# A change to a kernel

A Trainium2 kernel in raw Bass. Each change is traced through the code before it is run; then its result is given, and at the end why.

## The inputs

From the reference program:

~~~python
D_MODEL = 1024
BATCH = 1
SEQ = 512
DEPTH = 2
MIX_WIDTH = D_MODEL
ATTN_HEAD_DIM = 128
ATTN_HEADS = (MIX_WIDTH // 2) // ATTN_HEAD_DIM
ATTN_WIDTH = ATTN_HEADS * ATTN_HEAD_DIM
IDX_HEADS = 8
IDX_HEAD_DIM = 64
TOPK_MAX = 256
LRU_WIDTH = MIX_WIDTH - ATTN_WIDTH
LRU_BLOCKS = 8
LRU_BLOCK = LRU_WIDTH // LRU_BLOCKS
CONV_WIDTH = 4
LRU_C = 8.0
D_FF = 4 * D_MODEL
ROPE_THETA = 10000.0
Q_BLOCK = 128
LN_EPS = 1e-5
N_MOD = 6
SPLIT_SIZES = (ATTN_WIDTH, ATTN_WIDTH, ATTN_WIDTH,
               IDX_HEADS * IDX_HEAD_DIM, IDX_HEAD_DIM, IDX_HEADS,
               LRU_WIDTH, LRU_WIDTH)
IN_COLS = sum(SPLIT_SIZES)
kernel_name = "hymba_dsa_rglru_deepnorm_adaln"
~~~

The reference program's inputs, by name, type and shape:

~~~text
x: float32 [1, 512, 1024]
c: float32 [1, 1024]
positions: int32 [1, 512]
w_mod: float32 [2, 1024, 6144]
b_mod: float32 [2, 6144]
w_in: float32 [2, 1024, 3144]
conv_w: float32 [2, 4, 512]
conv_b: float32 [2, 512]
w_gate_a: float32 [2, 8, 64, 64]
b_gate_a: float32 [2, 512]
w_gate_x: float32 [2, 8, 64, 64]
b_gate_x: float32 [2, 512]
lru_lambda: float32 [2, 512]
g_attn_out: float32 [2, 512]
g_lru_out: float32 [2, 512]
w_out: float32 [2, 1024, 1024]
ln1_g: float32 [2, 1024]
ln1_b: float32 [2, 1024]
w_up: float32 [2, 1024, 4096]
w_down: float32 [2, 4096, 1024]
ln2_g: float32 [2, 1024]
ln2_b: float32 [2, 1024]
~~~

## The kernel

This version passes the check below. Parts that the changes do not touch are left out, as marked.

~~~python
import numpy as np
import concourse.bass as bass
from concourse import mybir
from contextlib import ExitStack
F32 = mybir.dt.float32
F32R = mybir.dt.float32r
I32 = mybir.dt.int32
ALU = mybir.AluOpType
ACT = mybir.ActivationFunctionType
AX_X = mybir.AxisListType.X
P = 128
DEPTH, D, T, DFF = 2, 1024, 512, 4096
DK = D // P
TT = T // P
HEADS, DH = 4, 128
IDX_HEADS, IDX_DH = 8, 64
TOPK = min(256, T // 4)
AW = HEADS * DH
LW = D - AW
LT = LW // P
# ... lines 21 to 31 left out
for _name, _n in (("q", AW), ("k", AW), ("v", AW), ("qi", IDX_HEADS * IDX_DH), ("kiwi", IDX_DH + IDX_HEADS),
# ... lines 33 to 35 left out
KIWI = IDX_DH + IDX_HEADS
PRE = ["qi", "xr", "v", "k", "q", "yg", "out0", "out1"]
# ... lines 38 to 49 left out
for _name, _n in (("b_mod", 6 * DK), ("conv_w", CONV * LT), ("conv_b", LT), ("b_gate_a", LT), ("b_gate_x", LT),
                  ("lru_lambda", LT), ("g_attn_out", HEADS), ("g_lru_out", LT), ("ln1_g", DK), ("ln1_b", DK),
# ... lines 52 to 62 left out
UNITS = [(i, h) for i in range(TT) for h in range(HEADS)]
# ... lines 64 to 66 left out
IDX = [(i, h) for i in range(1, TT) for h in range(IDX_HEADS)]
_pre = {b: [n + str(b) for n in PRE[:6]] for b in range(4)}
for _b in (0, 1):
    _pre[_b] += [f"o{i}" for i in range(TT) if i % 2 == _b]
for _b in (2, 3):
    _pre[_b] += [f"pt{u}" for u in range(len(UNITS)) if u % 2 == _b - 2]
for _b in range(4):
    _pre[_b] += [f"out0{_b}"]
_pre[4] = (["kiwi", "wi"] + [f"vt{m}" for m in range(HEADS)] + [f"gr{m}" for m in range(LT)] +
           [f"s{u}" for u in range(2, 16, 3)] + ["lms", "lrb", "out10", "sums", "rb"])
_pre[5] = ([f"idx{u}" for u in range(0, len(IDX), 2)] + [f"gi{m}" for m in range(0, LT)] +
           [f"s{u}" for u in range(0, 16, 3)] + ["at0", "at2", "out11", "mb"])
_pre[6] = [f"idx{u}" for u in range(1, len(IDX), 2)] + [f"s{u}" for u in range(1, 16, 3)] + ["at1", "at3", "out12"]
_pre[7] = ["out13"]
_chunk = {b: [f"up0{b}", f"down0{b}"] for b in range(4)}
for _b in range(4):
    _chunk[4 + _b] = [f"up1{_b}", f"down1{_b}"]
_post = {b: [] for b in range(8)}
_post[4], _post[5] = ["sums_b", "rb_b"], ["mb_b"]
def uses_before(b, name, l, c=None):
    per = len(_pre[b]) + NC * len(_chunk[b]) + len(_post[b])
    if c is not None:
        return l * per + c * len(_chunk[b]) + (len(_pre[b]) + _chunk[b].index(name) + 1)
    if name in _post[b]:
# ... lines 91 to 97 stand in the diff
    if c is None:
        return l * GROUPS + PRE.index(name)
    return l * GROUPS + c * len(CHUNK) + (len(PRE) + CHUNK.index(name))
def bank_set(name):
    return 4 if name in ("out1", "up1", "down1") else 0
ACC_AT = {1: 0, 2: 2 * P, 3: 5 * P}
def trunk_kernel(nc, A, out):
    ctx = ExitStack()
    with ctx:
        top = [(nc.sbuf_base + 63) // 64 * 64]
        def place(nbytes):
            at = top[0]
            top[0] += (nbytes + 31) // 32 * 32
            assert top[0] <= nc.sbuf_usable_end, (top[0], nc.sbuf_usable_end)
            return at
        def sb(name, shape, dt=F32, at=None):
            n = 4 * int(np.prod(shape[1:]))
            return nc.alloc_sbuf_tensor_at(name, shape, dt, offset=place(n) if at is None else at)
        K2 = 4 * T
        x = sb("resid", [P, DK, T])
        a_at = place(16 * K2)
        a_hi = sb("a_hi", [P, DK, T], F32R, a_at)
        a_lo = sb("a_lo", [P, DK, T], F32R, a_at + 8 * K2)
        probs = sb("probs", [P, 3, T], F32, a_at)
        an_sq = sb("attn_squares", [P, T], F32, a_at + 3 * K2)
        an = sb("attn_tokens", [P, TT, AW], F32, a_at + 12 * K2)
        sq_l = sb("lru_sq", [P, LT, T], F32, a_at + 4 * K2)
        lru_hi = sb("lru_hi", [P, LT, T], F32R, a_at)
        lru_lo = sb("lru_lo", [P, LT, T], F32R, a_at + 8 * K2)
        ys = sb("y_out", [P, TT, D], F32, a_at)
        g_last = sb("g_last", [P, D], F32, a_at + 8 * K2)
        b_last = sb("b_last", [P, D], F32, a_at + 10 * K2)
        b_at = place(16 * K2)
        b_hi = sb("b_hi", [P, DK, T], F32R, b_at)
        b_lo = sb("b_lo", [P, DK, T], F32R, b_at + 8 * K2)
        qi = sb("qi_rot", [P, 4, T], F32, b_at)
        th = sb("lru_root", [P, LT, T], F32, b_at)
        attn_hi = sb("attn_hi", [P, HEADS, T], F32R, b_at)
        q = sb("q_rot", [P, HEADS, T], F32, b_at + 4 * K2)
        k = sb("k_rot", [P, HEADS, T], F32, b_at + 8 * K2)
        v = sb("v_tok", [P, TT, AW], F32, b_at + 12 * K2)
# ... lines 139 to 141 left out
        w_lo_at = place(8 * K2)
        w_lo = sb("w_lo", [P, PAIRS, 2, T], F32R, w_lo_at)
        kiwi_raw = sb("kiwi_raw", [P, DK, KIWI], F32, b_at + 12 * K2)
        kiwi_hi = sb("kiwi_hi", [P, DK, KIWI], F32R, b_at + 12 * K2 + 4 * DK * KIWI)
        kiwi_lo = sb("kiwi_lo", [P, DK, KIWI], F32R, b_at + 12 * K2 + 8 * DK * KIWI)
        mod_at = place(MR * 8 * DK * P)
        mod_raw = sb("mod_raw", [P, MR, DK, 2 * P], F32, mod_at)
        ki = sb("ki_twice", [P, T])
# ... lines 150 to 155 left out
        xc_at = place(4 * K2)
        xc = sb("xc", [P, LT, T], F32, xc_at)
        first_mod = [sb(f"first_mod{n}", [P, DK, 2 * P], F32, at) for n, at in enumerate(
            [mod_at, mod_at + 4 * K2, b_at + 8 * K2, b_at + 12 * K2, xr_at, xc_at, mod_at, mod_at + 4 * K2])]
        yg_at = place(4 * K2)
        yg = sb("gelu_gate", [P, LT, T], F32, yg_at)
        assert yg_at == xc_at + 4 * K2
        late_sum = sb("late_sums", [P, LATE_PAIRS * 2 * P], F32, xc_at)
        next_sum = sb("next_sums", [P, 2, 2 * P], F32, xr_at + 2 * K2)
        ang = sb("angles", [P, 4, T], F32, yg_at)
        cos_m, sin_m, cos_i, sin_i = (sb(n, [P, T]) for n in ("cos_m", "sin_m", "cos_i", "sin_i"))
        acc_at = place(4 * 9 * P)
        acc = sb("idx_acc", [P, 9 * P], F32, acc_at)
        mask = sb("mask", [P, 9 * P], F32R, acc_at)
        root_diag = sb("root_diag", [P, 2, P], F32, acc_at)
        first_rows = sb("first_rows", [P, 2, T], F32, acc_at)
        c_rows = sb("c_rows", [DK, P], F32, acc_at + 2 * K2)
        ln_s = sb("ln_s", [P, T], F32, acc_at)
        ln_q = sb("ln_q", [P, T], F32, acc_at + K2)
        causal = sb("causal", [P, TT * P])
        full_at = place(2 * K2)
        rel = sb("idx_rel", [P, 2, T], F32, full_at)
        probs_t = sb("probs_t", [P, 2, T], F32, full_at)
# ... lines 179 to 184 stand in the diff
        relu = sb("ff_relu", [P, 2, T], F32, rope_at)
        ffsq = sb("ff_square", [P, 2, T], F32, rope_at + 2 * K2)
        attn_lo = sb("attn_lo", [P, HEADS, T], F32R, rope_at)
        lru_a = sb("lru_a", [P, LT, T], F32, rope_at)
        pos = sb("positions_b", [P, T], I32, rope_at)
        turns_i = sb("turns_i", [P, T], I32, rope_at + K2)
        posf = sb("positions_f", [P, T], F32, rope_at + 2 * K2)
        stage = sb("vec_rows", [P, DEPTH, P], F32, w_lo_at + 6 * K2)
        blk = sb("gate_blocks", [P, 2, LT, P])
        vecs = sb("vecs", [P, DEPTH, P])
        vec = sb("vec", [P, NV])
        ident = sb("ident", [P, P])
        ones_d = sb("ones_d", [P, P])
        csil = sb("csil", [P, DK])
        csil_w = sb("csil_window", [P, DK, 2 * MOD_ROWS - 1])
        quad_rows = sb("quad_rows", [P, MOD_ROWS])
        csil_d = sb("csil_d", [P, DK])
        ones_w = sb("ones_window", [P, 2 * MOD_ROWS - 1])
        mods = sb("mods", [P, 6 * DK])
        modn = sb("modn", [P, MODS_NEXT])
        gains = sb("gains", [P, 8, DK])
        small = sb("small", [P, 4, 16])
        wi = sb("wi", [P, TT, IDX_HEADS])
# ... lines 208 to 214 left out
        attn_ss, mix_var, mix_root = small[:, 3, 0:TT], small[:, 3, TT:TT + 2 * TT], stat[:, 4:6, :].rearrange("p a t -> p (a t)")
        banks = [ctx.enter_context(nc.psum_tensor(f"bank{b}", [P, T], F32)) for b in range(8)]
        def sem(name):
            return ctx.enter_context(nc.semaphore(name))
        full_s = [sem(f"bank_full{b}") for b in range(8)]
        free_s = [sem(f"bank_free{b}") for b in range(8)]
        raw_in = [sem(f"raw_in{s}") for s in range(PAIRS)]
        kiwi_in, kiwi_hi_s, kiwi_lo_s = sem("kiwi_in"), sem("kiwi_hi_done"), sem("kiwi_lo_done")
        hi_split, lo_split = sem("hi_split"), sem("lo_split")
        pair_used = sem("pair_used")
        lo_turn = sem("lo_turn")
        mod_in = [sem(f"mod_in{s}") for s in range(MR)]
        first_mod_in = [sem(f"first_mod_in{n}") for n in range(NEXT_PAIRS)]
        mods_out = sem("mods_out")
        mod_used = sem("mod_used")
        mod_rows_s, mods_turned = sem("mod_rows_out"), sem("mods_turned")
        mod_sum, late_rows_s = sem("mod_sum"), sem("late_rows_summed")
        gate_in = sem("gate_in")
        xn_ready = sem("xn_ready")
        a_hi_s, a_lo_s = sem("a_hi_done"), sem("a_lo_done")
# ... lines 235 to 241 stand in the diff
        attn_max, mask_ready = sem("attn_max"), sem("mask_ready")
        attn_sq, root_diag_s = sem("attn_squared"), sem("root_roots_ready")
        lru_squared, lru_gated = sem("decay_squared"), sem("lru_input_gated")
        pv_done = sem("pv_done")
        sq_ready, sq_added = sem("squares_ready"), sem("squares_added")
        ln_sq_s, ln_q_s, ln_s_s = sem("ln_squared"), sem("ln_q_added"), sem("ln_s_added")
        var_done, root_done = sem("var_done"), sem("root_done")
        roots_ready = sem("roots_ready")
        loads_begun, turns_begun = sem("loads_begun"), sem("turns_begun")
        gains_ready, vec_ready = sem("gains_ready"), sem("vec_ready")
        dve_step = sem("dve_step")
        p_in_c, p_in_b, p_b, p_in_small, p_in_pos, p_const = sem("p_in_c"), sem("p_in_b_mod"), sem("p_b_mod_turned"), sem("p_in_small"), sem("p_in_pos"), sem("p_const")
        x_in = [sem(f"x_in{s}") for s in range(FIRST_STAGES)]
        p_c, x_turned = sem("p_c_turned"), sem("x_turned")
        first_rows_s, first_cols_s, first_gains = sem("first_rows_out"), sem("first_cols_turned"), sem("first_gains")
        p_pe, p_act, p_dve = sem("p_pe"), sem("p_act"), sem("p_dve")
        p_ang, p_sin = sem("p_angles"), sem("p_sines")
        y_turned = [sem(f"y_turned{b}") for b in range(8)]
        gb_in, y_centred, y_rooted, y_scaled, stored = (sem(n) for n in ("gb_in", "y_centred", "y_rooted", "y_scaled", "stored"))
# ... lines 261 to 267 left out
            def settle(self):
                if self.n:
                    self.eng.wait_ge(self.s, self.n)
# ... lines 271 to 282 left out
        def vcol(name, j=0, n=1, src=vec):
# ... lines 284 to 289 left out
        def by_head(ap):
            return ap.rearrange("p (h n) -> p h n", h=HEADS)
        def mix_hi(kk):
            return lru_hi[:, kk - HEADS, :] if kk >= HEADS else attn_hi[:, kk, :]
        def mix_lo(kk):
            return lru_lo[:, kk - HEADS, :] if kk >= HEADS else attn_lo[:, kk, :]
        def pair_views(name, p):
            return [(raw[:, p, :, :], w_hi[:, p, :, :], w_lo[:, p, :, :])]
        block = ctx.enter_context(nc.Block())
        def load_first_mod(eng, s, half):
            col = half * D + s * 2 * P
            eng.dma_start(first_mod[2 * s + half][:, :, :], A["w_mod"][0, :, col:col + 2 * P]
                          .rearrange("(k p) n -> p k n", p=P)).then_inc(first_mod_in[2 * s + half], 16)
        @block.sync
        def _(sp):
            def load_pair(src, l, name, p, c=None):
                g = group_at(name, l, c)
                sp.wait_ge(lo_split, g * PAIRS + (p + 1))
                sp.sem_inc(loads_begun, 1)
                sp.dma_start(raw[:, p, :, :], src).then_inc(raw_in[p], 16)
# ... lines 310 to 315 stand in the diff
                load_first_mod(sp, s, 0)
                if s == FIRST_STAGES - 1:
                    sp.wait_ge(mod_used, 2)
                load_first_mod(sp, s, 1)
                sp.dma_start(xs[:, :, s * 2 * P:(s + 1) * 2 * P], A["x"][0, :, s * 2 * P:(s + 1) * 2 * P]
                             .rearrange("(n p) d -> p n d", p=P)).then_inc(x_in[s], 16)
                load_in(0, "qi", s)
            def layer(l):
                for name in PRE[:6]:
# ... lines 325 to 330 stand in the diff
                        sp.sem_inc(loads_begun, 1)
                        sp.dma_start(kiwi_raw[:, :, :], A["w_in"][l, :, COL["kiwi"]:COL["kiwi"] + KIWI]
                                     .rearrange("(k p) n -> p k n", p=P)).then_inc(kiwi_in, 16)
                for j, name in enumerate(PRE[6:]):
                    for p in range(PAIRS):
                        row = OUT_ORDER[2 * p] * P
                        load_pair(A["w_out"][l, row:row + 2 * P, j * T:(j + 1) * T]
                                  .rearrange("(k p) n -> p k n", p=P), l, name, p)
                def chunk(l, c, last):
                    for j in range(2):
                        for p in range(PAIRS):
                            load_pair(A["w_up"][l, 2 * p * P:(2 * p + 2) * P, bass.ds(c * D + j * T, T)]
                                      .rearrange("(k p) n -> p k n", p=P), l, f"up{j}", p, c)
                    for j in range(2):
                        for p in range(PAIRS):
                            load_pair(A["w_down"][l, bass.ds(c * D + 2 * p * P, 2 * P), j * T:(j + 1) * T]
                                      .rearrange("(k p) n -> p k n", p=P), l, f"down{j}", p, c)
                chunks(sp, l, chunk)
            layers(sp, layer)
            sp.wait_ge(full_s[7], uses_before(7, "up13", DEPTH - 1, NC - 1) + 1)
            for dst, name in ((g_last, "ln2_g"), (b_last, "ln2_b")):
                sp.dma_start(dst[:, :], A[name][DEPTH - 1:DEPTH, :].broadcast_to([P, D])).then_inc(gb_in, 16)
            def store(n, half):
                sp.dma_start(out[0, n * P:(n + 1) * P, half * T:(half + 1) * T],
                             ys[:, n, half * T:(half + 1) * T]).then_inc(stored, 16)
            for n in range(TT):
                sp.wait_ge(y_left, n + 1)
                store(n, 0)
                sp.wait_ge(y_right, n + 1)
                store(RIGHT_ORDER[n], 1)
            sp.wait_ge(stored, 16 * 2 * TT)
        @block.gpsimd
        def _(pool):
# ... lines 364 to 377 left out
            def layer(l):
# ... lines 379 to 394 left out
                def gated(m):
                    pool.wait_ge(free_s[5], uses_before(5, f"gi{m}", l) + 1)
                    pool.wait_ge(conv_done, l * LT + (m + 1))
                    gp.tensor_tensor(xc[:, m, :], xc[:, m, :], gi[:, m, :], ALU.mult).then_inc(lru_gated, 1)
# ... lines 399 to 459 left out
        def _(pe):
            mm = nc.tensor.matmul
            def turn(dst, src, idn):
                return nc.tensor.transpose(dst, src, idn)
# ... lines 464 to 476 left out
            def first_half(s, half):
                pe.wait_ge(p_dve, 2)
                if s and half == 0:
                    pe.wait_ge(first_rows_s, s)
                pe.wait_ge(first_mod_in[2 * s + half], 16)
                for kk in range(DK):
                    at = kk % QUADS * QUAD
                    last = mm(banks[7][at:at + MOD_ROWS, half * 2 * P:(half + 1) * 2 * P],
                              csil_w[:, kk, MOD_ROWS - 1:2 * MOD_ROWS - 1], first_mod[2 * s + half][:, kk, :],
                              start=(half == 0 and kk < QUADS), stop=(half == 1 and kk >= DK - QUADS))
# ... lines 487 to 507 left out
            def late_rows(l):
# ... lines 509 to 511 left out
                for half in range(2):
                    for row in range(MOD_ROWS):
                        n, at = 2 * row + half, row % QUADS * QUAD
                        last = mm(banks[7][at:at + MOD_ROWS, half * 2 * P:(half + 1) * 2 * P],
                                  ones_w[:, MOD_ROWS - 1 - row:2 * MOD_ROWS - 1 - row], late_sum[:, n * 2 * P:(n + 1) * 2 * P],
                                  start=(half == 0 and row < QUADS), stop=(half == 1 and row >= MOD_ROWS - QUADS))
# ... lines 518 to 532 left out
            def group(name, l, hi, lo, ready, c=None, order=range(DK), mods_before=None, spaced=False, between=None):
# ... lines 534 to 543 left out
                for upto, steps in parts:
                    for n, (p, s, m) in enumerate(steps):
# ... lines 546 to 565 left out
                        elif p < PAIRS - 1 and s == 1 and m == 3:
# ... lines 567 to 589 left out
            def idx_scores(i, l, heads=range(IDX_HEADS)):
                pe.wait_ge(rope_done, l * 13 + 5)
# ... lines 592 to 594 left out
                for h in heads:
                    u = IDX.index((i, h))
                    b, rows = 5 + u % 2, slice(h % 2 * IDX_DH, (h % 2 + 1) * IDX_DH)
                    mm(banks[b][:, 0:(i + 1) * P], qi[rows, h // 2, i * P:(i + 1) * P],
                       ki[rows, 0:(i + 1) * P], start=True, stop=True).then_inc(full_s[b], 1)
            def spread(b, name, l, src):
                pe.wait_ge(free_s[b], uses_before(b, name, l))
                for t in range(TT):
                    last = mm(banks[b][:, t * P:(t + 1) * P], src[:, t:t + 1].broadcast_to([P, P]), ident[:, :], start=True, stop=True)
# ... lines 604 to 616 left out
            def last_norm(l, n):
                def add(col, src, first=False, stop=False):
                    for t in range(TT):
                        last = mm(banks[4][:, col + t:col + t + 1], src[:, t * P:(t + 1) * P], ones_d[:, 0:1],
# ... lines 621 to 640 left out
            def layer_norm(l, tail, n):
                def add(col, src, first=False, stop=False):
                    for t in range(TT):
                        last = mm(banks[4][:, col + t:col + t + 1], src[:, t * P:(t + 1) * P], ones_d[:, 0:1],
# ... lines 645 to 666 left out
            def layer(l):
# ... lines 668 to 674 left out
                if l == 0:
# ... lines 676 to 686 left out
                    group("qi", l, a_high, a_low, a_ready(l * 2 * DK), between={
# ... lines 688 to 691 left out
                else:
                    group("qi", l, a_high, a_low, a_ready(l * 2 * DK), between={HALF: lambda: late_mod(l, 0)})
                late_mod(l, 1)
                pe.wait_ge(kiwi_lo_s, l + 1)
                pe.wait_ge(free_s[4], uses_before(4, "kiwi", l))
                for kk in range(DK):
                    o = banks[4][0:KIWI, :]
                    mm(o, kiwi_hi[:, kk, :], a_hi[:, kk, :], start=(kk == 0), stop=False)
                    mm(o, kiwi_hi[:, kk, :], a_lo[:, kk, :], start=False, stop=False)
                    last = mm(o, kiwi_lo[:, kk, :], a_hi[:, kk, :], start=False, stop=(kk == DK - 1))
                last.then_inc(full_s[4], 1)
                def idx_pair(i, j):
                    return lambda: idx_scores(i, l, (2 * j, 2 * j + 1))
                def turn_v(m):
                    def run():
                        pe.wait_ge(free_s[m], uses_before(m, f"v{m}", l) + 1)
                        pe.wait_ge(free_s[4], uses_before(4, f"vt{m}", l))
                        for n in range(TT):
                            last = turn(banks[4][:, n * P:(n + 1) * P], ring[:, ring_of("v", m), n * P:(n + 1) * P], ident[:, :])
                        last.then_inc(full_s[4], 1)
                    return run
                def turn_wi():
                    pe.wait_ge(free_s[4], uses_before(4, "kiwi", l) + 1)
# ... lines 715 to 721 stand in the diff
                    **dict(zip((20, 23, 26, 29), (idx_pair(1, j) for j in range(IDX_HEADS // 2)))),
                    HALF - 1: turn_wi, HALF: lambda: turn_mods() if l else late_mod(l, 2)})
                late_mod(l, 3)
                group("v", l, a_high, a_low, nothing, between={
                    **{4 * j + 2: idx_pair(2, j) for j in range(IDX_HEADS // 2)},
                    **{HALF + 4 * j + 2: idx_pair(3, j) for j in range(IDX_HEADS // 2)}, HALF: lambda: late_mod(l, 4)})
                late_mod(l, 5)
                group("k", l, a_high, a_low, nothing, between={
                    **dict(zip((2, 6, 11, 15), map(turn_v, range(HEADS)))),
                    HALF + 1: lambda: late_mod(l, 6)})
                late_mod(l, 7)
                def gate_pair(m):
                    def run():
                        pe.wait_ge(gate_in, l * 64 + 64)
                        pe.wait_ge(conv_done, l * LT + (m + 1))
                        for g, (b, name) in enumerate(((4, f"gr{m}"), (5, f"gi{m}"))):
                            pe.wait_ge(free_s[b], uses_before(b, name, l))
                            mm(banks[b][:, :], blk[:, g, m, :], xc[:, m, :], start=True, stop=True).then_inc(full_s[b], 1)
                    return run
                group("q", l, a_high, a_low, nothing, between={
# ... lines 742 to 761 left out
                def values(u):
# ... lines 763 to 770 left out
                    last.then_inc(full_s[b] if h == HEADS - 1 else pv_done, 1)
# ... lines 772 to 778 left out
                pe.wait_ge(rope_done, l * 13 + 13)
# ... lines 780 to 792 left out
                def turn_tile(i):
                    def run():
# ... lines 795 to 797 left out
                        for h in range(HEADS):
# ... lines 799 to 830 left out
        def _(act):
            af = nc.scalar.activation
            act.dma_start(c_rows[:, :], A["c"].rearrange("b (t p) -> (b t) p", p=P)).then_inc(p_in_c, 16)
            def load_vector(name):
                at, n = VEC[name]
                src = A[name]
                if name == "conv_w":
                    src = src.rearrange("l j (t p) -> (j t) l p", p=P)
                else:
                    src = src.rearrange("l (t p) -> t l p", p=P)
                act.dma_start(stage[at:at + n, :, :], src).then_inc(p_in_b if name == "b_mod" else p_in_small, 16)
# ... lines 842 to 845 left out
            af(csil[:, :], banks[4][:, 0:DK], ACT.Sigmoid).then_inc(p_sin, 1)
# ... lines 847 to 850 left out
            af(vecs[:, 0, 0:6 * DK], banks[1][:, 0:6 * DK], ACT.Copy).then_inc(p_act, 1)
            def vectors_out():
                act.wait_ge(p_pe, 1)
                act.wait_ge(first_gains, 2)
                for l in range(DEPTH):
                    last = af(vecs[:, l, 0:NV], banks[3][:, l * P:l * P + NV], ACT.Copy)
                last.then_inc(p_act, 1)
            def lambdas():
                act.wait_ge(p_act, 2)
                at, n = VEC["lru_lambda"]
                af(spt[:, 0, :, :], vecs[:, :, at:at + n], ACT.Abs).then_inc(p_sin, 1)
                act.wait_ge(p_sin, 2)
                af(spt[:, 0, :, :], spt[:, 0, :, :], ACT.Exp, scale=-1.0).then_inc(p_sin, 1)
            def split_hi(name, l, p, c=None):
# ... lines 865 to 868 left out
                elif name == "qi":
                    act.wait_ge(full_s[7], uses_before(7, "out13", l))
                elif name == "up0":
# ... lines 872 to 877 left out
                for src, hi, _ in pair_views(name, p):
                    last = af(hi, src, ACT.Copy)
# ... lines 880 to 888 left out
            def first_stage(s):
# ... lines 890 to 892 left out
                af(first_rows[:, s % 2, :], banks[7][:, :], ACT.Copy).then_inc(first_rows_s, 1)
                split_hi("qi", 0, s)
                act.wait_ge(first_gains, 2 * s + 2)
                for kk in (2 * s, 2 * s + 1):
                    src, g, b = banks[5 + kk % 2][:, :], gains[:, 0, kk:kk + 1], gains[:, 1, kk:kk + 1]
                    act.wait_ge(x_turned, kk + 1)
                    act.wait_ge(a_lo_s, kk + 1)
                    af(full[:, kk % 2, :], src, ACT.Identity, bias=b, scale=g)
                    af(a_hi[:, kk, :], src, ACT.Identity, bias=b, scale=g).then_inc(a_hi_s, 1)
                if s == 0:
                    vectors_out()
                for kk in (2 * s, 2 * s + 1):
                    af(x[:, kk, :], banks[5 + kk % 2][:, :], ACT.Copy, scale=ALPHA).then_inc(x_scaled, 1)
# ... lines 906 to 923 left out
                af(stat[:, 2, :], stat[:, 2, :], ACT.Sqrt).then_inc(root_done, 1)
            def layer(l):
                if l == 0:
                    for s in range(FIRST_STAGES):
                        first_stage(s)
                        if s == 1:
                            lambdas()
                else:
                    act.wait_ge(gains_ready, l * 2 + 1)
                    for kk in range(DK):
                        a_tile(l, 0, kk)
                        if kk == 1:
                            split_hi("qi", l, 2)
                        if kk == 3:
                            split_hi("qi", l, 3)
                act.wait_ge(kiwi_in, 16 * (l + 1))
                af(kiwi_hi[:, :, :], kiwi_raw[:, :, :], ACT.Copy).then_inc(kiwi_hi_s, 1)
                if l == 0:
                    act.wait_ge(p_ang, 1)
                    for dst, src in ((sin_m, 0), (sin_i, 1), (cos_m, 2), (cos_i, 3)):
# ... lines 944 to 960 stand in the diff
                    af(dst, banks[m][:, :], ACT.Copy, scale=scale)
                    ring_free(name, m)
                    for at in range(0, P, 2 * half):
                        af(ring[at:at + half, r, :], banks[m][at + half:at + 2 * half, :], ACT.Copy, scale=scale)
# ... lines 965 to 988 stand in the diff
                           scale=vcol("conv_w", (CONV - 1) * LT + m))
                        af(xr[:, m, CONV - 1:], banks[m][:, :], ACT.Copy).then_inc(free_s[m], 1)
                def idx_relu(i, heads=range(IDX_HEADS)):
                    if (i, heads[0]) == IDX[0]:
                        act.wait_ge(a_lo_s, l * 2 * DK + (DK + 2))
                    for h in heads:
                        u = IDX.index((i, h))
                        b = 5 + u % 2
                        act.wait_ge(full_s[b], uses_before(b, f"idx{u}", l) + 1)
                        act.wait_ge(idx_acc, l * len(IDX) + (u + 1))
                        af(rel[:, u % 2, 0:(i + 1) * P], banks[b][:, 0:(i + 1) * P], ACT.Relu).then_inc(free_s[b], 1)
                if l:
                    act.wait_ge(late_rows_s, 1)
                    af(mod_rows[:, :], banks[7][:, :], ACT.Copy).then_inc(mod_rows_s, 1)
                split_hi("v", l, 0)
                act.wait_ge(full_s[4], uses_before(4, "wi", l) + 1)
                af(wi[:, :, :].rearrange("p t h -> p (t h)"), banks[4][:, 0:TT * IDX_HEADS], ACT.Copy,
                   scale=IDX_HEADS ** -0.5).then_inc(free_s[4], 1)
                def scale_some(n):
                    if l:
# ... lines 1009 to 1023 left out
                def v_out_first():
                    for m in range(HEADS):
                        ring_free("v", m)
                        act.wait_ge(full_s[m], uses_before(m, f"v{m}", l) + 1)
                        af(ring[:, ring_of("v", m), :], banks[m][:, :], ACT.Copy).then_inc(free_s[m], 1)
                def vt_out(m):
                    act.wait_ge(full_s[4], uses_before(4, f"vt{m}", l) + 1)
                    af(v[:, :, m * DH:(m + 1) * DH], banks[4][:, :].rearrange("p (t d) -> p t d", t=TT),
                       ACT.Copy).then_inc(free_s[4], 1)
# ... lines 1033 to 1043 left out
                def k_out():
                    for m in range(HEADS):
# ... lines 1046 to 1048 left out
                def q_out():
                    for m in range(HEADS):
# ... lines 1051 to 1074 left out
                act.wait_ge(rope_done, l * 13 + 13)
# ... lines 1076 to 1090 left out
                def probs_turned(u):
# ... lines 1092 to 1094 left out
                    if u >= 2:
                        i2, h2 = UNITS[u - 2]
                        if h2 == HEADS - 1:
# ... lines 1098 to 1101 left out
                    af(probs_t[:, u % 2, 0:n], banks[b][:, 0:n], ACT.Copy).then_inc(free_s[b], 1)
# ... lines 1103 to 1109 left out
                for u in range(len(UNITS)):
# ... lines 1111 to 1115 left out
                    if u in (7, 11, 15):
                        attn_squares(u // HEADS - 1)
                    if u in (6, 8, 10, 12):
                        m = u // 2 - 3
                        act.wait_ge(lru_out, l * LT + (m + 1))
                        af(sq_l[:, m, :], xc[:, m, :], ACT.Square).then_inc(sq_ready, 1)
# ... lines 1122 to 1124 left out
                def lru_high(m):
                    act.wait_ge(m_full, l * LT + (m + 2))
                    af(lru_hi[:, m, :], xc[:, m, :], ACT.Copy).then_inc(b_hi_s, 1)
                def attn_high(i):
                    b = 5 + i % 2
                    act.wait_ge(free_s[b], uses_before(b, f"at{i}", l) + 1)
                    af(attn_hi[:, :, i * P:(i + 1) * P], by_head(at_full[:, i % 2, :]), ACT.Copy).then_inc(b_hi_s, 1)
# ... lines 1132 to 1138 left out
                if l == 0:
                    act.wait_ge(mod_used, NEXT_PAIRS + LATE_PAIRS)
                    af(mod_rows[:, :], banks[7][:, :], ACT.Copy).then_inc(mod_rows_s, 1)
# ... lines 1142 to 1159 left out
                def chunk(l, c, last):
                    def hidden(j):
                        def hi(t):
# ... lines 1163 to 1165 left out
                            af(b_hi[:, t, :], ffsq[:, t % 2, :], ACT.Copy).then_inc(b_hi_s, 1)
# ... lines 1167 to 1182 left out
                    else:
                        base = l * 2 + 1
                        slot(l, "down1", lambda: ln_squares(l, base, range(4), "down0", c), c)
                        if l < DEPTH - 1:
                            split_hi("qi", l + 1, 0)
                            split_hi("qi", l + 1, 1)
# ... lines 1189 to 1199 left out
        def _(ve):
            v_ = nc.vector
            step = Chain(ve, dve_step)
            tt, ts, stt = v_.tensor_tensor, v_.tensor_scalar, v_.scalar_tensor_tensor
# ... lines 1204 to 1217 left out
            step(tt(quad_rows[:, :], ident[:, 0:MOD_ROWS], ident[:, QUAD:QUAD + MOD_ROWS], ALU.add))
            for j in range(2, QUADS):
                step.settle()
                step(tt(quad_rows[:, :], quad_rows[:, :], ident[:, j * QUAD:j * QUAD + MOD_ROWS], ALU.add))
            step.settle()
            ve.wait_ge(p_sin, 1)
            tt(csil[:, :], csil[:, :], banks[4][:, 0:DK], ALU.mult).then_inc(p_dve, 1)
# ... lines 1225 to 1228 left out
            def lambdas():
                ve.wait_ge(p_sin, 3)
# ... lines 1231 to 1237 left out
                step(tt(z, z, e, ALU.mult))
                step.settle()
                step(tt(z2, z, z, ALU.mult))
# ... lines 1241 to 1252 left out
            def next_gains(l_next, g_prev, b_prev):
                at, _ = VEC["b_mod"]
                step(tt(modn[:, :], modn[:, :], vecs[:, l_next, at:at + MODS_NEXT], ALU.add))
                step.settle()
                fold_gains(0, modn[:, 0:DK], modn[:, DK:2 * DK], g_prev, b_prev)
            def fold_gains(blk, shift, scale, g, b):
# ... lines 1259 to 1264 left out
                tt(B, B, shift, ALU.add).then_inc(gains_ready, 1)
# ... lines 1266 to 1304 left out
            def split_lo(name, l, p, c=None):
# ... lines 1306 to 1309 left out
                for src, hi, lo in pair_views(name, p):
                    last = tt(lo, src, hi.bitcast(F32), ALU.subtract)
                last.then_inc(lo_split, 1)
            def center(kk):
                step(tt(x[:, kk, :], x[:, kk, :], banks[5][:, :], ALU.subtract))
            def norm_tile(kk):
                step.settle()
                tt(x[:, kk, :], x[:, kk, :], banks[4][:, :], ALU.mult).then_inc(xn_ready, 1)
# ... lines 1318 to 1340 left out
            def a_lo_tile(l, blk, kk):
                ve.wait_ge(a_hi_s, l * 2 * DK + (blk * DK + kk + 1))
                tt(a_lo[:, kk, :], full[:, kk % 2, :], a_hi[:, kk, :].bitcast(F32), ALU.subtract).then_inc(a_lo_s, 1)
            def first_stage(s):
# ... lines 1345 to 1347 left out
                tt(gains[:, 1, 2 * s:2 * s + 2], banks[4][:, col:col + 2], vecs[:, 0, at + 2 * s:at + 2 * s + 2],
# ... lines 1349 to 1351 left out
                split_lo("qi", 0, s)
                for kk in (2 * s, 2 * s + 1):
                    a_lo_tile(0, 0, kk)
            def ln_stats(l, tail, n):
# ... lines 1356 to 1358 left out
                step(tt(stat[:, 2, :], stat[:, 0, :], stat[:, 0, :], ALU.mult))
                step.settle()
                step(tt(stat[:, 2, :], stat[:, 1, :], stat[:, 2, :], ALU.subtract))
# ... lines 1362 to 1374 left out
            def ln_sum(l, name, m, c=None):
# ... lines 1376 to 1379 left out
                else:
                    step.settle()
                    ins = tt(ln_s[:, :], ln_s[:, :], x[:, m, :], ALU.add)
# ... lines 1383 to 1394 left out
            def layer(l):
# ... lines 1396 to 1409 left out
                    angles_parts(TWO_PI[2:])
                    angles_folded()
                    first_stage(2)
                    lambdas()
                    layer_vectors()
                    first_stage(3)
                    ve.sem_inc(mods_out, 1)
                    ve.sem_inc(gains_ready, 1)
                    ve.wait_ge(p_const, 7)
                    step.restart()
                else:
                    norms(l, 0, lambda n: split_lo("qi", l, n + 2), (3, 5))
                    layer_vectors()
                ve.wait_ge(kiwi_hi_s, l + 1)
                tt(kiwi_lo[:, :, :], kiwi_raw[:, :, :], kiwi_hi[:, :, :].bitcast(F32), ALU.subtract).then_inc(kiwi_lo_s, 1)
                def rope(name, m, dst, cos, sin):
                    swapped = ring[:, ring_of(name, m), :]
                    ve.wait_ge(free_s[m], uses_before(m, f"{name}{m}", l) + 1)
                    step(tt(swapped, swapped, sin[:, :], ALU.mult))
                    step(tt(dst, dst, cos[:, :], ALU.mult))
# ... lines 1430 to 1440 stand in the diff
                    tt(qi[:, m, :], qi[:, m, :], swapped, ALU.add).then_inc(rope_done, 1)
                def qi_cosines():
                    if l == 0:
                        ve.wait_ge(p_sin, 7)
                    for m in range(4):
                        qi_cosine(m)
                def qi_sines():
                    for m in range(4):
# ... lines 1449 to 1460 stand in the diff
                    for h in heads:
                        u = IDX.index((i, h))
                        b = 5 + u % 2
                        n = (i + 1) * P
                        ve.wait_ge(free_s[b], uses_before(b, f"idx{u}", l) + 1)
                        if h:
                            ve.wait_ge(idx_acc, l * len(IDX) + (2 + u))
                        stt(acc_of(i), rel[:, u % 2, 0:n], wi[:, i, h:h + 1],
                            acc_of(i) if h else causal[:, (TT - 1 - i) * P:TT * P], ALU.mult, ALU.add).then_inc(idx_acc, 1)
                rounds = [0]
                per = TOPK // 8
                def topk(upto):
                    for r in range(rounds[0], upto):
                        i = 1 + r // per
                        if r % per == 0:
                            ve.wait_ge(idx_acc, l * len(IDX) + (2 + i * IDX_HEADS))
                            ve.sem_inc(dve_step, 1)
                            step.n += 1
                        step.settle()
                        step(v_.max(best[:, :], acc_of(i)))
# ... lines 1481 to 1491 left out
                def conv(m):
# ... lines 1493 to 1495 left out
                    for j in range(CONV - 1):
                        if j:
                            step.settle()
                        ins = stt(xc[:, m, :], xr[:, m, j:j + T], vcol("conv_w", j * LT + m), xc[:, m, :], ALU.mult, ALU.add)
# ... lines 1500 to 1503 left out
                def late_mods():
                    at, _ = VEC["b_mod"]
                    ve.wait_ge(mods_turned, l + 1)
                    tt(mods[:, MODS_NEXT:].rearrange("p (r t) -> p r t", t=TT),
# ... lines 1508 to 1547 left out
                def lru_scan(m):
# ... lines 1549 to 1551 left out
                    step(tt(th[:, m, :], th[:, m, :], xc[:, m, :], ALU.mult))
                    step.settle()
                    step(v_.tensor_tensor_scan(gi[:, m, :], lru_a[:, m, :], th[:, m, :], 0.0, ALU.mult, ALU.add))
                def lru_gelu(m):
                    step.settle()
                    ve.wait_ge(free_s[m], uses_before(m, f"yg{m}", l) + 1)
                    tt(xc[:, m, :], gi[:, m, :], yg[:, m, :], ALU.mult).then_inc(lru_out, 1)
                def k_out():
                    for m in range(HEADS):
                        rope("k", m, k[:, m, :], cos_m, sin_m)
                def q_out():
                    for m in range(HEADS):
# ... lines 1564 to 1586 left out
                def attn_tile(i):
                    b, us = i % 2, slice(i * HEADS, (i + 1) * HEADS)
                    for u in (i * HEADS + 2, i * HEADS + 3):
# ... lines 1590 to 1593 left out
                    tt(by_head(an[:, i, :]), by_head(banks[b][:, :]), rinv[:, us].unsqueeze(2).broadcast_to([P, HEADS, DH]),
                       ALU.mult).then_inc(free_s[b], 1)
                row_max(0)
                for u in range(len(UNITS)):
# ... lines 1598 to 1605 left out
                    if u in (9, 11, 13):
# ... lines 1607 to 1610 left out
                        tt(sq_l[:, 0, :], sq_l[:, 0, :], sq_l[:, m, :], ALU.add).then_inc(sq_added, 1)
                    if u in (6, 10, 14):
                        attn_tile((u - 6) // HEADS)
# ... lines 1614 to 1634 left out
                def lru_merge(m):
                    ve.wait_ge(full_s[4], uses_before(4, "lrb", l) + 1)
                    stt(xc[:, m, :], xc[:, m, :], vcol("g_lru_out", m), banks[4][:, :], ALU.mult, ALU.mult).then_inc(m_full, 1)
                def lru_low(m):
                    ve.wait_ge(b_hi_s, l * (5 * DK) + (m + 1))
                    tt(lru_lo[:, m, :], xc[:, m, :], lru_hi[:, m, :].bitcast(F32), ALU.subtract).then_inc(b_lo_s, 1)
                def attn_merge(i):
# ... lines 1642 to 1645 left out
                    tt(by_head(at_full[:, i % 2, :]), by_head(banks[b][:, :]),
                       vcol("g_attn_out", 0, HEADS).unsqueeze(2).broadcast_to([P, HEADS, P]), ALU.mult).then_inc(free_s[b], 1)
                def attn_low(i):
                    ve.wait_ge(b_hi_s, l * (5 * DK) + (LT + i + 1))
                    tt(attn_lo[:, :, i * P:(i + 1) * P], by_head(at_full[:, i % 2, :]),
# ... lines 1651 to 1693 left out
                def chunk(l, c, last):
                    def hidden(j):
                        b0 = l * (5 * DK) + c * DK + DK
                        def lo(t):
                            ve.wait_ge(b_hi_s, b0 + (t + 1))
                            tt(b_lo[:, t, :], ffsq[:, t % 2, :], b_hi[:, t, :].bitcast(F32), ALU.subtract).then_inc(b_lo_s, 1)
                        def run():
                            for m in range(4):
# ... lines 1702 to 1706 left out
                                tt(ffsq[:, t % 2, :], relu[:, t % 2, :], relu[:, t % 2, :], ALU.mult).then_inc(ff_sq, 1)
# ... lines 1708 to 1746 left out
                    else:
# ... lines 1748 to 1750 left out
                        if l < DEPTH - 1:
                            ve.wait_ge(mods_out, (l + 1) * (NC + 1) + 1)
                            next_gains(l + 1, vcol("ln2_g", 0, DK), vcol("ln2_b", 0, DK))
                            split_lo("qi", l + 1, 0)
                            split_lo("qi", l + 1, 1)
# ... lines 1756 to 1765 left out
            step(tt(stat[:, 2, :], stat[:, 0, :], stat[:, 0, :], ALU.mult))
            step.settle()
            step(tt(stat[:, 2, :], stat[:, 1, :], stat[:, 2, :], ALU.subtract))
# ... lines 1769 to 1777 left out
            def right_scale(k):
                n = RIGHT_ORDER[k]
                ve.wait_ge(y_centred, k + 1)
                tt(ys[:, n, T:2 * T], banks[4 + n][:, :], g_last[:, T:2 * T], ALU.mult).then_inc(y_scaled, 1)
# ... lines 1782 to 1797 left out
def rope_frequencies():
    out = np.zeros((P, 2), np.float32)
    for col, (dim, per) in enumerate(((DH, 64), (IDX_DH, 32))):
# ... lines 1801 to 1817 left out
~~~

## The check

Each version is built for the chip and then run in the instruction-level simulator with its race detector on. The run must end, and the outputs must be finite and agree with the reference within bounds. A version can fail by a data race, a semaphore race, a deadlock, NaN or inf, wrong values, a read of memory that it has not written, or a refusal by the build. The simulator fills memory that was never written with NaN and refuses most reads of bytes that still belong to an earlier tile.

## Change 1, to the kernel above

~~~diff
--- before.py
+++ after.py
@@ -91,7 +91,7 @@
         return l * per + (len(_pre[b]) + NC * len(_chunk[b]) + _post[b].index(name) + 1)
     return l * per + (_pre[b].index(name) + 1)
 RING = 4
-RING_TILES = [f"qi{m}" for m in range(4)] + ["kiwi", "kiwi_swapped"] + [n + str(m) for n in "vkq" for m in range(HEADS)]
+RING_TILES = [f"qi{m}" for m in range(4)] + [n + str(m) for n in "vkq" for m in range(HEADS)]
 def ring_of(name, m=""):
     return RING_TILES.index(f"{name}{m}") % RING
 def group_at(name, l, c=None):
@@ -179,6 +179,8 @@
         full = sb("unsplit", [P, 2, T], F32, full_at)
         lru_a2 = sb("lru_a_squared", [P, 2, T], F32, full_at)
         mod_rows = sb("mod_rows", [P, T], F32, yg_at + K2)
+        kiwi = sb("kiwi", [P, T], F32, yg_at + 2 * K2)
+        kiwi_swapped = sb("kiwi_swapped", [P, T], F32, yg_at + 3 * K2)
         at_full = sb("attn_full", [P, 2, T], F32, yg_at + 2 * K2)
         rope_at = place(4 * K2)
         ring = sb("turned_ring", [P, RING, T], F32, rope_at)
@@ -235,7 +237,7 @@
         x_scaled = sem("x_scaled")
         m_full, b_hi_s, b_lo_s = sem("merged_full"), sem("b_hi_done"), sem("b_lo_done")
         ff_sq = sem("ff_squared")
-        rope_done, qi_cos = sem("rope_done"), sem("qi_by_cosine")
+        rope_done, qi_cos, qi_swapped = sem("rope_done"), sem("qi_by_cosine"), sem("qi_halves_swapped")
         idx_acc = sem("idx_accumulated")
         decay_done = sem("decay_done")
         conv_done, lru_exp, lru_m, lru_sqrt, lru_out = (sem(n) for n in ("conv_done", "lru_exp", "lru_m", "lru_sqrt", "lru_out"))
@@ -310,6 +312,13 @@
             def load_in(l, name, p):
                 load_pair(A["w_in"][l, 2 * p * P:(2 * p + 2) * P, COL[name]:COL[name] + T]
                           .rearrange("(k p) n -> p k n", p=P), l, name, p)
+            def swap_qi(l):
+                half = IDX_DH // 2
+                for m in range(4):
+                    sp.wait_ge(free_s[m], uses_before(m, f"qi{m}", l) + 1)
+                for at in range(0, P, half):
+                    src = at + half if at % IDX_DH == 0 else at - half
+                    sp.dma_start(ring[at:at + half, :, :], xc[src:src + half, :, :]).then_inc(qi_swapped, 16)
             for s in range(FIRST_STAGES):
                 if s == FIRST_STAGES - 1:
                     sp.wait_ge(mod_used, 1)
@@ -325,6 +334,8 @@
                     for p in range(PAIRS):
                         if l or name != "qi":
                             load_in(l, name, p)
+                        if (name, p) == ("v", 1):
+                            swap_qi(l)
                     if name == "qi":
                         sp.wait_ge(full_s[7], uses_before(7, "out13", l))
                         sp.wait_ge(mod_used, 4)
@@ -715,7 +726,7 @@
                     pe.wait_ge(free_s[4], uses_before(4, "wi", l))
                     for n in range(TT):
                         last = turn(banks[4][:, n * IDX_HEADS:(n + 1) * IDX_HEADS],
-                                    ring[64:64 + IDX_HEADS, ring_of("kiwi"), n * P:(n + 1) * P],
+                                    kiwi[64:64 + IDX_HEADS, n * P:(n + 1) * P],
                                     ident[64:64 + IDX_HEADS, 64:64 + IDX_HEADS])
                     last.then_inc(full_s[4], 1)
                 group("xr", l, a_high, a_low, nothing, between={
@@ -944,17 +955,12 @@
                         af(dst[:, :], ang[:, src, :], ACT.Sin).then_inc(p_sin, 1)
                 def ring_free(name, m=""):
                     t = RING_TILES.index(f"{name}{m}") - RING
-                    if t < 0:
-                        return
                     if t < 4:
                         act.wait_ge(rope_done, l * 13 + (t + 1))
-                    elif t < 6:
-                        act.wait_ge(rope_done, l * 13 + 5)
-                        act.wait_ge(full_s[4], uses_before(4, "wi", l) + 1)
-                    elif t < 6 + HEADS:
-                        act.wait_ge(full_s[4], uses_before(4, f"vt{t - 6}", l) + 1)
+                    elif t < 4 + HEADS:
+                        act.wait_ge(full_s[4], uses_before(4, f"vt{t - 4}", l) + 1)
                     else:
-                        act.wait_ge(rope_done, l * 13 + (t - 4))
+                        act.wait_ge(rope_done, l * 13 + (t - 2))
                 def rope_tile(name, dst, m, scale=1.0, half=64):
                     r = ring_of(name, m)
                     act.wait_ge(full_s[m], uses_before(m, f"{name}{m}", l) + 1)
@@ -965,24 +971,20 @@
                         last = af(ring[at + half:at + 2 * half, r, :], banks[m][at:at + half, :], ACT.Copy, scale=scale)
                     last.then_inc(free_s[m], 1)
                 def qi_out():
-                    half = IDX_DH // 2
                     for m in range(4):
-                        r = ring_of("qi", m)
-                        act.wait_ge(qi_cos, l * 4 + (m + 1))
-                        ring_free("qi", m)
-                        for at in range(0, P, 2 * half):
-                            af(ring[at:at + half, r, :], banks[m][at + half:at + 2 * half, :], ACT.Copy)
-                            last = af(ring[at + half:at + 2 * half, r, :], banks[m][at:at + half, :], ACT.Copy)
-                        last.then_inc(free_s[m], 1)
+                        act.wait_ge(full_s[m], uses_before(m, f"qi{m}", l) + 1)
+                        af(xc[:, m, :], banks[m][:, :], ACT.Copy).then_inc(free_s[m], 1)
                 act.wait_ge(vec_ready, l + 1)
                 slot(l, "xr", qi_out)
-                ring_free("kiwi")
-                ring_free("kiwi_swapped")
                 act.wait_ge(full_s[4], uses_before(4, "kiwi", l) + 1)
-                af(ring[0:KIWI, ring_of("kiwi"), :], banks[4][0:KIWI, :], ACT.Copy)
-                af(ring[0:32, ring_of("kiwi_swapped"), :], banks[4][32:64, :], ACT.Copy)
-                af(ring[32:64, ring_of("kiwi_swapped"), :], banks[4][0:32, :], ACT.Copy).then_inc(free_s[4], 1)
+                if l == 0:
+                    act.wait_ge(p_sin, 7)
+                af(kiwi[0:KIWI, :], banks[4][0:KIWI, :], ACT.Copy)
+                af(kiwi_swapped[0:32, :], banks[4][32:64, :], ACT.Copy)
+                af(kiwi_swapped[32:64, :], banks[4][0:32, :], ACT.Copy).then_inc(free_s[4], 1)
                 def xr_out():
+                    act.wait_ge(qi_cos, l * 4 + 4)
+                    act.wait_ge(qi_swapped, 64 * (l + 1))
                     for m in range(LT):
                         act.wait_ge(full_s[m], uses_before(m, f"xr{m}", l) + 1)
                         af(xc[:, m, :], banks[m][:, :], ACT.Identity, bias=vcol("conv_b", m),
@@ -1430,11 +1432,11 @@
                     step.settle()
                     tt(dst, dst, swapped, ALU.add).then_inc(rope_done, 1)
                 def qi_cosine(m):
-                    ve.wait_ge(full_s[m], uses_before(m, f"qi{m}", l) + 1)
-                    tt(qi[:, m, :], banks[m][:, :], cos_i[:, :], ALU.mult).then_inc(qi_cos, 1)
+                    ve.wait_ge(free_s[m], uses_before(m, f"qi{m}", l) + 1)
+                    tt(qi[:, m, :], xc[:, m, :], cos_i[:, :], ALU.mult).then_inc(qi_cos, 1)
                 def qi_sine(m):
                     swapped = ring[:, ring_of("qi", m), :]
-                    ve.wait_ge(free_s[m], uses_before(m, f"qi{m}", l) + 1)
+                    ve.wait_ge(qi_swapped, 64 * (l + 1))
                     step(tt(swapped, swapped, sin_i[:, :], ALU.mult))
                     step.settle()
                     ve.wait_ge(qi_cos, l * 4 + (m + 1))
@@ -1449,12 +1451,11 @@
                         qi_sine(m)
                 slot(l, "xr", (none, qi_cosines, qi_sines))
                 ve.wait_ge(free_s[4], uses_before(4, "kiwi", l) + 1)
-                straight, swapped = ring[:, ring_of("kiwi"), :], ring[:, ring_of("kiwi_swapped"), :]
-                step(tt(straight[0:64], straight[0:64], cos_i[0:64, :], ALU.mult))
-                step(tt(swapped[0:64], swapped[0:64], sin_i[0:64, :], ALU.mult))
-                step.settle()
-                tt(ki[0:64, :], straight[0:64], swapped[0:64], ALU.add)
-                tt(ki[64:P, :], straight[0:64], swapped[0:64], ALU.add).then_inc(rope_done, 1)
+                step(tt(kiwi[0:64], kiwi[0:64], cos_i[0:64, :], ALU.mult))
+                step(tt(kiwi_swapped[0:64], kiwi_swapped[0:64], sin_i[0:64, :], ALU.mult))
+                step.settle()
+                tt(ki[0:64, :], kiwi[0:64], kiwi_swapped[0:64], ALU.add)
+                tt(ki[64:P, :], kiwi[0:64], kiwi_swapped[0:64], ALU.add).then_inc(rope_done, 1)
                 def idx_add(i, heads):
                     if (i, heads[0]) == IDX[0]:
                         ve.wait_ge(free_s[4], uses_before(4, "wi", l) + 1)
~~~

### Trace

1. Hunks in order.
- `RING_TILES` drops `kiwi` and `kiwi_swapped`: 16 names over 4 slots.
- New tiles `kiwi` at yg_at+2*K2 and `kiwi_swapped` at yg_at+3*K2, each [P, T] F32.
- New semaphore `qi_swapped`.
- SP gains `swap_qi`: four waits on `free_s[0..3]`, then four DMAs from `xc` to `ring`. It is called after the load of ("v", 1).
- PE `turn_wi` reads `kiwi[64:72]`.
- ACT: `ring_free` is renumbered. `qi_out` copies banks 0..3 to `xc`. The kiwi copies go to the new tiles behind `p_sin` 7. `xr_out` waits on `qi_cos` and `qi_swapped`.
- DVE: `qi_cosine` reads `xc` after `free_s`, `qi_sine` waits on `qi_swapped`, and the kiwi rope uses the new tiles.

2. Ring numbering. The indices are qi 0..3, v 4..7, k 8..11, q 12..15, so each m sits in slot m. For v, t=0..3 and the wait is `rope_done` l*13+1..4, the four qi ropes. For k, t=4..7 and the wait is vt0..vt3, whose transposes read the v slots. For q, t=8..11 and t-2 gives 6..9. Per layer `rope_done` is qi 1..4, kiwi 5, k 6..9, q 10..13, so 6..9 are the k ropes that used those slots. No caller with t<0 remains: qi and kiwi no longer call `ring_free`. The numbering is right.

3. Swap indices. With half=32, `at` = 0, 32, 64, 96 gives `src` = 32, 0, 96, 64. That matches the old halves copy, since each block of 64 partitions exchanges its halves. Both sides are [32, 4, 512] F32, with partitions in dim 0 and slot m matching `xc` m. All 128 rows of the four slots are written. Four DMAs give 64 per layer, and the waits are for 64*(l+1). A DMA semaphore is meaningful only at the full count, as the Trainium skill's DMA page states. These waits take the full sum of all four, so an intermediate value cannot pass them. Layer 1's DMAs follow `free_s` values that descend from layer 0's finished work.

4. Does `xc` hold its data before it is read? ACT waits for `full_s[m]` of qi m, copies, and increments `free_s[m]`. SP waits for all four values uses_before+1 before any DMA, and DVE waits for the same value per m. The bank goes back to PE only after the copy, and DVE no longer reads the bank, so its old `full_s` wait is not missed.

5. Are those bytes overwritten too soon? `xr_out` writes `xc[:, m, :]`. It now starts with `qi_cos` >= l*4+4 (all four DVE reads) and `qi_swapped` >= 64*(l+1) (all DMA reads). Both kinds of reader are covered in both layers.

6. What held the ring before the DMAs? In layer 0, `pos`, `turns_i` and `posf` share rope_at. ACT passes `p_ang` before the sines, then runs `qi_out`, and its `free_s` reaches SP. In addition, PE's qi group ends only after DVE's `a_lo_s` of stages 2 and 3, which DVE issues after `angles_folded`. In layer 1, `ffsq` and `relu` belong to chunks whose products PE consumed and whose norm feeds `a_hi` and `a_lo`. `full_s` of qi comes after those. The old `qi_cos` link is not needed for this order.

7. Can SP block the rest? The load of v pair 1 waits for `lo_split` 2*4+2=10. The qi load itself waits for 1, so these counts imply an offset of one group set in a left-out line; 10 then means qi 0..3 and xr 0, 1 are split. SP next waits for `qi_out`, which needs PE's qi group and ACT's place in slot xr. The qi and xr loads were all issued before v, and so was the kiwi load, which follows qi. Nothing before `qi_out` needs v pair 2.
DVE's `qi_sines` waits for SP, and SP needs DVE's split of xr pair 1. `qi_sines` is third of `(none, qi_cosines, qi_sines)`. The body of `slot` is left out. The three-function layout leaves room for pair 1 to be split ahead of the third, and no printed line places it later.
After the swap, v pairs 2 and 3 load. ACT's `xr_out` waits on the DMAs and on `qi_cos`, neither of which waits on `xr_out`. No cycle appears.

8. `kiwi` tiles against their neighbours. `ang[:, 2]` and `ang[:, 3]` lie on the same bytes. ACT reads them for the cosines, and `p_sin` reaches 1+2+4=7 before its kiwi copies, so the new wait can be met and closes the overwrite. `mod_rows` sits at yg_at+K2 and ends where `kiwi` begins. `at_full` and `yg` overlap `kiwi`. In this layer ACT waits for `wi` and for `rope_done` 6 or more in `q_out` before those later tiles, so kiwi's sum (5) is finished.

9. `late_sum` starts at xc_at and, by the assertion, runs into yg. Six times 1024 columns make 24 pairs of 256; with 8 next pairs there are 16 late ones, 16*1024 bytes = 8*K2, all of `xc` and `yg`. For layer 1, PE's `late_rows` reads it. The new `xc` and `kiwi` writes stand before ACT's `late_rows_s` wait. Are they ordered after that read? `qi_out` waits for qi's `full_s`. If `late_rows` runs at or before `late_mod(l, 0)` in the middle of group qi, matmul order closes it, since the Trainium skill's tensor page has matmuls complete in program order. The kiwi copy waits for a bank-4 result issued after `late_mod(l, 1)`, so it is safe even later. The printed xr list has `turn_mods` and no `late_rows`, so the row sum comes no later than `late_mod(l, 1)`. The calling line is left out. Only a call after the qi group would leave `xc` exposed, and the printed lines do not show one.

10. In layer 0, `first_mod[5]` also covers `xc`. Its matmuls in `first_half` stage 2 precede the end of qi's group on PE. DVE's late sums for layer 1 come after layer 0's use.

11. Legality and written bytes. `kiwi[0:KIWI]` has 72 rows written, and PE reads 64..71 after `free_s[4]`. `kiwi_swapped` rows 0..63 are written, and DVE reads exactly those. `tt` inputs start at partition 0 in both tiles, so no quadrants differ. DVE's writes to rows 0..63 are disjoint from PE's read of 64..71. The DMAs touch SBUF only and do no cast. No new space is taken.

12. Forecast. The riskiest new access is the layer 1 write of `xc` over `late_sum`, closed by qi's `full_s` if the row sums stand inside or before group qi. Next is the DMA into `ring`, closed by `free_s` and `qi_swapped`. Both residual doubts rest on left-out lines, and the printed waits match the new dependencies, so the version is expected to pass.

Verdict before the run: it passes the check (chance of passing: 69 in 100).

### Result

The version passed the check. It also gave the right result on a Trainium2 chip.

## Why change 1 passed

A near version failed with a data race:

~~~text
RaceCondition: Single-core race (core 0)
WRITE(kiwi_113) without proper synchronization with prior op READ(angles_95) which is Activation instruction #57, but this WRITE is only synchronized with Activation instructions through #54.
Prior Instruction I-6245 : ACT Activation out=[dt.float32@cos_m_96_set:[[512, 128], [1, 512]]] in=[dt.float32@angles_95_set+1024:[[2048, 128], [1, 512]], 0, 1, 0] func=ActivationFunctionType.Sin  update:S[p_sines]++1
Current Instruction I-6269 : ACT Activation wait:S[bank_full4]>=2 out=[dt.float32@kiwi_113_set:[[512, 72], [1, 512]]] in=[dt.float32@bank4_set:[[512, 72], [1, 512]], 0, 1, 0] func=ActivationFunctionType.Copy 
~~~

From that version to this one:

~~~diff
--- before.py
+++ after.py
@@ -978,4 +978,6 @@
                 slot(l, "xr", qi_out)
                 act.wait_ge(full_s[4], uses_before(4, "kiwi", l) + 1)
+                if l == 0:
+                    act.wait_ge(p_sin, 7)
                 af(kiwi[0:KIWI, :], banks[4][0:KIWI, :], ACT.Copy)
                 af(kiwi_swapped[0:32, :], banks[4][32:64, :], ACT.Copy)
~~~

The change puts `kiwi` at `yg_at + 2 * K2`. `ang` starts at `yg_at`, so `ang[:, 2]` and `kiwi` share bytes, as do `ang[:, 3]` and `kiwi_swapped`. Before the change the kiwi copies went to the ring.

In layer 0, ACT reads `ang[:, 2]` and `ang[:, 3]` for the cosines and later writes `kiwi` and `kiwi_swapped`. The wait `act.wait_ge(p_sin, 7)` keeps this right. One sigmoid, two lambda steps and four sines make 7, so the count is met only when all four sines have completed.

The near version lacked that wait. Its message pairs I-6245, the `Sin` that reads `angles_95_set+1024` (element 2*512, so `ang[:, 2]`), with I-6269, the 72-row write of `kiwi_113`. The write was synchronized with ACT only through #54, and the read is #57. DVE's own `ve.wait_ge(p_sin, 7)` before its cosine products does not help, since the ACT write did not wait for that work.

The rule for this case comes from the message: for these two ACT instructions on the same bytes, a read followed by a write, the checker wants a wait or an explicit drain between them. The Trainium skill calls ACT's queue strict FIFO and measures stale same-engine read-after-write, but does not settle this write-after-read case. The near version on a chip: not run.

The trace in hindsight. The forecast was right. Step 8 decided it: it found the overlap of `kiwi` and `kiwi_swapped` with `ang` and closed it with the new wait, counting 1+2+4=7. The near version's message confirms that overlap.

Steps 6, 7, 9 and 10 rest partly on left-out lines: the order before the ring DMAs, the body of `slot`, the place where `late_rows` is called, and when DVE forms the late sums. The pass shows no deadlock and no reported race at those places under the check. Step 12 named the `late_sum` overlap as the riskiest access, while the near run broke at the one in step 8.

To carry over. When a tile is moved onto the bytes of a setup-time tile, check that its first writer stands behind a wait or an explicit drain that covers the last reader's completion, even when both run on ACT; a wait made by another engine covers it only if the writer in turn waits for work which that engine does after its wait.
